# A change to a kernel

A Trainium2 kernel in raw Bass. Each change is traced through the code before it is run; then its result is given, and at the end why.

## The inputs

From the reference program:

~~~python
D_MODEL = 2048
BATCH = 1
SEQ = 512
DEPTH = 2
GRID_W = 64
HEAD_DIM = 128
A_HEADS = 8
A_KV_HEADS = 2
B_HEADS = 4
B_Q_LORA = 512
B_KV_LORA = 256
B_NOPE = 128
B_ROPE = 64
B_V = 128
C_HEADS = 4
WIN_ROWS = 8
WIN_COLS = 16
D_MIX = A_HEADS * HEAD_DIM + B_HEADS * B_V + C_HEADS * HEAD_DIM
Q_BLOCK = 128
ROPE_THETA = 10000.0
NORM_EPS = 1e-6
IN_SPLITS = (
    A_HEADS * HEAD_DIM,
    A_KV_HEADS * HEAD_DIM,
    A_KV_HEADS * HEAD_DIM,
    A_HEADS * HEAD_DIM,
    B_Q_LORA,
    B_KV_LORA,
    B_ROPE,
    B_HEADS * B_V,
    C_HEADS * HEAD_DIM,
    C_HEADS * HEAD_DIM,
    C_HEADS * HEAD_DIM,
    C_HEADS * HEAD_DIM,
)
D_IN = sum(IN_SPLITS)
D_MIX_2 = D_MODEL
EPS = 1e-6
SWA_HEAD_DIM = 64
SWA_HEADS = D_MIX_2 // 2 // SWA_HEAD_DIM
SWA_KV_HEADS = 4
SWA_GROUP = SWA_HEADS // SWA_KV_HEADS
SWA_WIDTH = SWA_HEADS * SWA_HEAD_DIM
SWA_KV_WIDTH = SWA_KV_HEADS * SWA_HEAD_DIM
WINDOW = 128
ROT_DIM = SWA_HEAD_DIM // 4
ROPE_THETA_2 = 500000.0
SG_GROUPS = 8
def setup_inputs(seed=0):
    out = dict(first_inputs(seed))
    for name, value in second_inputs(seed + 1).items():
        if name != "x":
            out[name + "_2"] = value
    return out
def setup_inputs(seed=0):
    import zlib
    import numpy as np
    out = dict(_drawn_inputs(seed))
    spreads = {}
    factors = {'b_mod_2': 4.894,
     'g_post_2': 4.7,
     'swa_sinks_2': 37.338,
     'sg_b_2': 4.845,
     'sg_ln_g_2': 8.0,
     'sg_ln_b_2': 47.18,
     'gla_b_gate_2': 6.691,
     'gla_norm_g_2': 5.774}
    for name, (base, spread) in spreads.items():
        noise = np.random.default_rng([zlib.crc32(name.encode()), seed]).standard_normal(out[name].shape)
        drawn = base * np.exp(spread * noise) if base else spread * noise
        out[name] = __import__('jax').numpy.asarray(drawn.astype(out[name].dtype))
    for name, factor in factors.items():
        out[name] = (out[name] * factor).astype(out[name].dtype)
    return out
~~~

## The kernel

This version passes the check below. Parts that the changes do not touch are left out, as marked.

~~~python
from contextlib import ExitStack
import numpy as np
import concourse.bass as bass
from concourse import mybir
F32 = mybir.dt.float32
F32R = mybir.dt.float32r
I32 = mybir.dt.int32
ALU = mybir.AluOpType
ACT = mybir.ActivationFunctionType
AX = mybir.AxisListType
P = 128
SEQ = 512
TT = SEQ // P
DM = 2048
KC = DM // P
PW = 512
ND = KC // 2
RS, RH = 2, 4
NOUT = DM // PW
NIN, NIN2 = 12, 11
NINS = NIN, NIN2
NP, NP2 = NIN + NOUT, NIN2 + NOUT
# ... lines 23 to 25 left out
B_Q, B_KV, B_NOPE, B_ROPE, B_V = 512, 256, 128, 64, 128
# ... lines 27 to 29 left out
B_CKV_W = B_KV + B_ROPE
# ... lines 31 to 38 left out
MASKED = -1e30
S_H, S_KV, S_D, ROT = 16, 4, 64, 16
S_SC = S_D ** -0.5
# ... lines 42 to 47 stand in the diff
class Count:
    def __init__(self, sem, per, credit=0):
        self.sem, self.per, self.credit = sem, per, credit
        self.made = 0
    def at(self, blk, l, n):
        return l * self.per[blk] + (self.credit + n + (2 * self.per[0] if blk else 0))
# ... lines 54 to 58 left out
def tables():
    t = np.arange(SEQ)
    row, col = t // GRID_W, t % GRID_W
    def axial(width):
        n = width // 2
# ... lines 64 to 71 left out
        return np.ascontiguousarray(out.reshape(2, TT, P, width).transpose(2, 0, 1, 3))
# ... lines 73 to 78 left out
def tables_2():
# ... lines 80 to 89 left out
    for n in range(LEVELS):
        half = CHUNK >> (n + 1)
        m = t // (2 * half) * (2 * half) + half - 1
        sums[:, n, :] = ((u > m) & (u <= t)) | ((u > t) & (u <= m))
        masks[:, n, :] = (u // (2 * half) == t // (2 * half)) & (u // half % 2 == 0) & (t // half % 2 == 1)
# ... lines 95 to 100 left out
def build(nc, io, only_first=False):
    with ExitStack() as ctx:
# ... lines 103 to 106 left out
        sb_at = {}
        def sb(name, shape, dt=F32, at=None):
            size = int(np.prod(shape[1:])) * 4
            offset = place[0] if at is None else at
            t = nc.alloc_sbuf_tensor_at(name, shape, dt, offset=offset, align_bytes=4)
            if at is None:
                sb_at[name] = offset
                place[0] += size
                assert place[0] <= base + arena_bytes, (name, place[0] - base)
            return t
# ... lines 117 to 122 left out
        whi = sb("whi", [P, RH, 2, PW], F32R)
        wlo = sb("wlo", [P, RH, 2, PW], F32R)
        zone_at = place[0]
# ... lines 126 to 132 stand in the diff
        rows = sb("rows", [P, P])
        cols = sb("cols", [P, 96])
        csil = sb("csil", [P, KC])
        ctmp = sb("ctmp", [P, KC])
        ones = sb("ones", [P, 2])
# ... lines 138 to 144 left out
        wmod_at = sb_at["wmod"]
# ... lines 146 to 154 left out
        mv = sb("mv", [P, TT, 2], at=wmod_at + 2304)
        decay = sb("decay", [P, 2, 8], at=wmod_at + 2336)
        es = sb("es", [P, 4], at=wmod_at + 2400)
# ... lines 158 to 163 stand in the diff
            size = int(np.prod(shape))
            names = "abcd"[:len(shape)]
            v = of[:, first:first + size]
            if len(shape) == 1:
                return v
            return v.rearrange(f"p ({' '.join(names)}) -> p {' '.join(names)}",
                               **{n: s for n, s in zip(names, shape)})
        xs = view(0, TT, DM)
# ... lines 172 to 175 left out
        bank = [ctx.enter_context(nc.psum_tensor(f"bank{i}", [P, 512], F32)) for i in range(8)]
        LIN, JOB, OUTB, SCORE, TURN = bank[0:4], bank[0:2], bank[2:4], bank[4:6], bank[6:8]
# ... lines 178 to 180 left out
        MSUM = bank[7]
        rpb_dram = nc.dram_tensor("rpb_pad", (2 * C_H * RPB_R, RPB_P), F32, kind="Internal").ap()
# ... lines 183 to 188 left out
        def count(name, per1, per2=None, credit=0):
            return Count(sem(name), (per1, per1 if per2 is None else per2), credit)
# ... lines 191 to 198 left out
        w_landed = [count(f"w_landed{s}", 16 * NP * ND // RS, 16 * NP2 * ND // RS) for s in range(RS)]
        hi_done = count("hi_done", NP * ND, NP2 * ND)
        lo_done = count("lo_done", NP * ND, NP2 * ND, credit=RS)
        w_used = count("w_used", NP * (ND - 1), NP2 * (ND - 1), credit=RH - 1)
        lin_done = count("lin_done", NP * TT, NP2 * TT, credit=1)
        lin_free = [count(f"lin_free{t}", NP, NP2, credit=1) for t in range(TT)]
        xp_done = count("xp_done", 2 * KC)
        xp_hi = count("xp_hi", 2 * KC)
        xp_free = count("xp_free", 2 * KC, credit=4)
        J1, J2 = 46, 39
        job_done = count("job_done", J1, J2)
        job_ev = count("job_ev", J1, J2, credit=2)
        score_done = count("score_done", UNITS)
        max_done = count("max_done", UNITS)
        exp_done = count("exp_done", UNITS, credit=2)
        turn_done = count("turn_done", UNITS, credit=4)
        pt_done = count("pt_done", UNITS, credit=2)
        pv_done = count("pv_done", UNITS, credit=4)
        fin_done = count("fin_done", UNITS, credit=2)
        sq_done = count("sq_done", TT + TT * NOUT, TT + TT * NOUT)
        tanh_done = count("tanh_done", 16, 16)
        prep = count("prep", 15, 18, credit=TT)
# ... lines 221 to 242 left out
        ajob_ev = count("ajob_ev", 0, 17, credit=2)
# ... lines 244 to 252 left out
        end_in = count("end_in", 16, 16)
        gain_in = count("gain_in", 16, 16 * 3)
        x_saved = count("x_saved", 16 * TT)
# ... lines 256 to 262 stand in the diff
        aside = {}
        def apart(eng):
            if eng not in aside:
                aside[eng] = sem(f"aside{len(aside)}")
            eng.sem_inc(aside[eng], 1)
        block = ctx.enter_context(nc.Block())
        qT_c, kT_c, v_c = view(ZT, C_H, SEQ), view(ZK, C_H, SEQ), view(ZV, TT, PW)
        g_c = view(ZQ, C_H, GM, GRID_W)
        q_a, kv_a = view(ZQ, TT, A_H * HD), view(ZV, TT, 2 * A_KV * HD)
        qT_a, kT_a = view(ZT, 4, SEQ), view(ZK, A_KV, SEQ)
        cq_b, ckv_b = view(ZQ, TT, B_Q), view(ZV, TT, B_CKV_W)
        wuq, wukv = view(PP, 4, 768), view(ZK, 2, 1024)
# ... lines 275 to 294 left out
        BR_C = dict(name="C", first=0, heads=C_H, scores=scores_c, v=lambda h, kt: v_c[:, kt, h * HD:(h + 1) * HD],
                    y=Y_C, j0=1)
        BR_A = dict(name="A", first=16, heads=A_H, scores=scores_a,
                    v=lambda h, kt: kv_a[:, kt, (A_KV + h // 4) * HD:(A_KV + h // 4 + 1) * HD], y=0, j0=9)
        BR_B = dict(name="B", first=48, heads=B_H, scores=scores_b, v=lambda h, kt: v_b[:, kt, h * HD:(h + 1) * HD],
                    y=Y_B, j0=19)
        def turn_job(srcs, width, dst, scale=1.0):
            return ("turn", srcs, width, dst, scale)
# ... lines 303 to 313 left out
        JOBS_B1 = [turn_job([cq_b[:, t, tok(r)] for t in range(TT)], P, cqT[:, r, :], cols[:, B_QC + r:B_QC + r + 1])
# ... lines 315 to 317 left out
                  [turn_job([ckv_b[:, t, B_KV:B_CKV_W] for t in range(TT)], B_ROPE, kpT[0:B_ROPE, :])]
# ... lines 319 to 330 left out
        qT_s, kT_s = view(ZT, 4, SEQ), view(ZK, S_KV, SEQ)
# ... lines 332 to 336 left out
        BR_S = dict(name="S", first=0, heads=S_H, scores=scores_s, y=0, j0=1, blk=1,
# ... lines 338 to 350 left out
        qk_g, vv_g = view(ZV, TT, 2, G_H * G_DK), view(ZK, TT, G_H * G_DV)
# ... lines 352 to 374 left out
        def _(sp):
            def double(blk, l, p, j, w, col, width=PW):
                sp.wait_ge(lo_done.sem, lo_done.at(blk, l, p * ND + j + 1 - RS))
                apart(sp)
# ... lines 379 to 398 stand in the diff
            for t in range(TT):
                sp.dma_start(Y[:, t, :], x_in[:, t, :]).then_inc(boot_x[t], 16)
            sp.wait_ge(boot_pe, 1)
            with sp.Fori(0, 2) as l:
                sp.dma_start(rows[0:KC, :], io["norm_pre"][bass.ds(l, 1), :].rearrange("o (k p) -> (o k) p", p=P))\
                  .then_inc(small_in.sem, 16)
                sp.dma_start(rows[KC:KC + 4, :], io["b_q_norm"][bass.ds(l, 1), :].rearrange("o (k p) -> (o k) p", p=P))\
# ... lines 406 to 412 stand in the diff
                sp.wait_ge(g_built.sem, g_built.at(0, l, 16 * 2 * C_H))
                apart(sp)
# ... lines 415 to 421 stand in the diff
                apart(sp)
                sp.dma_start(view(PP + 3072, 2 * TT * HD), io["rope_a"].rearrange("p a t d -> p (a t d)"))\
                  .then_inc(a_in.sem, 16)
# ... lines 425 to 431 stand in the diff
                apart(sp)
                sp.dma_start(view(PP, 4, 768), io["b_w_uq"][bass.ds(l, 1)].rearrange("o (k p) n -> p (o k) n", p=P))\
                  .then_inc(b_in.sem, 16)
                sp.dma_start(view(ZK, 2, 1024), io["b_w_ukv"][bass.ds(l, 1)].rearrange("o (k p) n -> p (o k) n", p=P))\
# ... lines 436 to 438 left out
                in_panel(l, 10, B_CKV0, B_CKV_W)
                in_panel(l, 11, B_G0)
                out_panel(0, l, NIN, io["w_out"], 0, LEAD)
                sp.wait_ge(fin_done.sem, fin_done.at(0, l, UNITS))
                apart(sp)
                spread(view(ZT, DM), io["norm_post"][bass.ds(l, 1), :], gain_in)
                out_panel(0, l, NIN, io["w_out"], LEAD)
# ... lines 446 to 452 stand in the diff
            sp.wait_ge(mod_added.sem, mod_added.at(0, 2, 0))
            apart(sp)
# ... lines 455 to 460 left out
            def rows_in(first, src):
                n = src.shape[-1] // P
                sp.dma_start(rows[first:first + n, :], src.rearrange("o (k p) -> (o k) p", p=P)).then_inc(small_in.sem, 16)
            with sp.Fori(0, 2) as l:
                one = bass.ds(l, 1)
                sp.wait_ge(job_ev.sem, job_ev.at(1, l, 0))
                apart(sp)
# ... lines 468 to 474 left out
                apart(sp)
# ... lines 476 to 478 left out
                with sp.Fori(0, 3) as p:
                    for j in range(ND):
                        double(1, l, p, j, io["w_in_2"], p * PW)
                with sp.Fori(3, 7) as p:
# ... lines 483 to 487 left out
                apart(sp)
# ... lines 489 to 494 left out
                with sp.Fori(8, 11) as p:
# ... lines 496 to 498 left out
                apart(sp)
                sp.dma_start(gsum, io["gla_sums"]).then_inc(gla_in.sem, 16)
                sp.dma_start(gmasks, io["gla_masks"]).then_inc(gla_in.sem, 16)
                out_panel(1, l, NIN2, io["w_out_2"], 0, LEAD)
                sp.wait_ge(prep.sem, prep.at(1, l, Y_READY + 1))
                apart(sp)
                spread(view(ZT, DM), mod_dram[one, 2 * DM:3 * DM], gain_in)
                spread(view(ZV, DM), io["b_mod_2"][one, 2 * DM:3 * DM], gain_in)
                spread(view(ZK, DM), io["g_post_2"][one, :], gain_in)
                out_panel(1, l, NIN2, io["w_out_2"], LEAD)
                sp.wait_ge(x_saved.sem, x_saved.at(1, l, 16 * TT))
                apart(sp)
                sp.dma_start(xs, x_dram).then_inc(end_in.sem, 16)
                with sp.Fori(NIN2 + 1, NP2) as p:
                    out_panel(1, l, p, io["w_out_2"])
            sp.wait_ge(x_saved.sem, x_saved.at(1, 2, 16 * TT))
            apart(sp)
        @block.tensor
        def _(pe):
            def panel(blk, l, p, width=PW, src=None, n0=0):
                if src is not None:
# ... lines 520 to 525 stand in the diff
                        hi_w, lo_w = whi[:, j % RH, a, 0:width], wlo[:, j % RH, a, 0:width]
                        if src is not None:
                            pe.wait_ge(xp_free.sem, xp_free.at(blk, l, n0 + k + 1))
                            if k + 4 < KC:
                                turns(blk, l, n0, k + 4, src)
                        for t in range(TT):
                            if k == 0:
                                pe.wait_ge(lin_free[t].sem, lin_free[t].at(blk, l, p))
                            out = LIN[t][:, 0:width]
                            hi_x, lo_x = act_hi[:, k, tok(t)], act_lo[:, k, tok(t)]
                            pe.matmul(out, hi_x, lo_w, start=(k == 0), stop=False)
                            pe.matmul(out, hi_x, hi_w, start=False, stop=False)
                            mm = pe.matmul(out, lo_x, hi_w, start=False, stop=(k == KC - 1))
                            if k == KC - 1:
                                mm.then_inc(lin_done.sem, 1)
                    if j < ND - 1:
                        mm.then_inc(w_used.sem, 1)
            def turns(blk, l, n0, k, src):
                if src is xs and k % (KC // 2) == 0:
                    pe.wait_ge(prep.sem, prep.at(blk, l, XS_READY + (2 * k // KC + 1) * TT))
                pe.wait_ge(xp_free.sem, xp_free.at(blk, l, n0 + k + 1 - 4))
                for t in range(TT):
                    tr = pe.transpose(XP[k % 4][:, tok(t)], src[:, t, tok(k)], ident[:, :])
                tr.then_inc(xp_done.sem, 1)
            def job(blk, l, n, jb):
                kind, parts, width, dst, scale = jb
                pe.wait_ge(job_ev.sem, job_ev.at(blk, l, n + 1 - 2))
                apart(pe)
                if kind == "turn":
                    for t, src in enumerate(parts):
                        mm = pe.transpose(JOB[n % 2][0:width, t * src.shape[0]:(t + 1) * src.shape[0]], src,
                                          ident[0:src.shape[0], 0:src.shape[0]])
                else:
                    for r, (lhs, rhs) in enumerate(parts):
                        mm = pe.matmul(JOB[n % 2][0:lhs.shape[-1], 0:width], lhs, rhs, start=(r == 0), stop=(r == len(parts) - 1))
                mm.then_inc(job_done.sem, 1)
            def score(blk, l, br, i):
                u = br["first"] + i
# ... lines 564 to 569 left out
            def turn(blk, l, br, i):
                u = br["first"] + i
# ... lines 572 to 576 left out
            def pv(blk, l, br, i):
                u = br["first"] + i
# ... lines 579 to 585 left out
            def attention(blk, l, br, early=None):
# ... lines 587 to 594 left out
                    if i >= 3:
                        pv(blk, l, br, i - 3)
                pe.wait_ge(fin_done.sem, fin_done.at(blk, l, br["first"] + n))
# ... lines 598 to 607 stand in the diff
            pe.sem_inc(w_used.sem, w_used.credit)
            pe.sem_inc(mod_sum.sem, mod_sum.credit)
            pe.sem_inc(lin_done.sem, lin_done.credit)
            pe.sem_inc(turn_done.sem, turn_done.credit)
            pe.sem_inc(pv_done.sem, pv_done.credit)
# ... lines 613 to 615 left out
            pe.wait_ge(boot_dve, 1)
            with pe.Fori(0, 2) as l:
                pe.wait_ge(small_in.sem, small_in.at(0, l, 48))
# ... lines 619 to 639 stand in the diff
                    job(0, l, j0 + n, jb)
                def next_queries(h):
                    if h + 1 < A_H:
# ... lines 643 to 653 stand in the diff
                    job(0, l, n, jb)
                    n += 1
                pe.wait_ge(b_in.sem, b_in.at(0, l, 48))
# ... lines 657 to 661 left out
                for jb in JOBS_B3:
                    job(0, l, n, jb)
                    n += 1
# ... lines 665 to 673 stand in the diff
                    mm = pe.matmul(OUTB[n % 2][:, c:c + w], lhs, rhs, start=True, stop=True)
                mm.then_inc(ajob_done.sem, 1)
            def decay_sums(l, n, level, pr):
                ajob(l, n, [(gsum[:, level, :], la[:, 2 * pr + i, :], i * 256, 256) for i in range(2)])
            def level_turns(l, g, level, t):
# ... lines 679 to 683 left out
                for w in range(2):
                    for hp in range(2):
                        src = qk_g[:, t, w, tok(hp)] if level == LEVELS else qke[:, s % 2, t % 2, w, tok(hp)]
                        mm = pe.transpose(TURN[g % 2][:, tok(2 * w + hp)], src, ident[:, :])
                mm.then_inc(gt_done.sem, 1)
            def level_scores(l, g):
# ... lines 690 to 694 left out
                for hp in range(2):
                    for e in range(2):
                        half = slice(e * G_DK, (e + 1) * G_DK)
                        mm = pe.matmul(LEVEL[g % 2][e][:, tok(hp)], qkT[half, g % 2, 2 + hp, :], qkT[half, g % 2, hp, :],
                                       start=True, stop=True)
                mm.then_inc(gs_done.sem, 1)
            def gla(l):
# ... lines 702 to 722 left out
                for c in range(7):
                    t, half = c // 2, slice(c % 2 * CHUNK, (c % 2 + 1) * CHUNK)
                    pe.wait_ge(job_ev.sem, job_ev.at(1, l, 32 + c + 1 - 2))
                    apart(pe)
                    for hp in range(2):
                        for e in range(2):
                            h = 2 * hp + e
                            mm = pe.matmul(JOB[c % 2][e * G_DK:(e + 1) * G_DK, tok(hp)],
                                           kt_g[half, t, h * G_DK:(h + 1) * G_DK], vv_g[half, t, tok(h)],
# ... lines 732 to 762 left out
            with pe.Fori(0, 2) as l:
# ... lines 764 to 782 left out
                with pe.Fori(7, 11) as p:
                    panel(1, l, p)
# ... lines 785 to 798 left out
                panel(1, l, NIN2, src=Y, n0=KC)
                apart(pe)
                with pe.Fori(NIN2 + 1, NP2) as p:
                    panel(1, l, p)
        @block.scalar
        def _(act):
            def split_hi(blk, l, p, j, width=PW):
# ... lines 806 to 808 left out
                act.activation(whi[:, j % RH, :, 0:width], stage[:, j % RS, :, 0:width], ACT.Copy)\
                   .then_inc(hi_done.sem, 1)
            def panel(blk, l, p, take, width=PW, after=True, next_width=PW, between=None, turned=None):
                if turned:
                    for k in range(2 * LEAD):
                        turned(k)
                for j in range(LEAD, ND):
                    split_hi(blk, l, p, j, width)
                    if turned:
                        turned(2 * j)
                        turned(2 * j + 1)
                    if between:
                        between(j)
                if after:
                    for j in range(LEAD):
                        split_hi(blk, l, p + 1, j, next_width)
                if take:
                    take(l, p)
            def take_copy(dst, width=PW, blk=0):
                def go(l, p):
                    for t in (0, 2):
                        act.wait_ge(lin_done.sem, lin_done.at(blk, l, p * TT + t + 1))
                        act.activation(dst(t, p), LIN[t][:, 0:width], ACT.Copy).then_inc(lin_free[t].sem, 1)
                return go
            def take_tanh(blk=0):
                def go(l, p):
                    for t in range(TT):
# ... lines 836 to 838 left out
                        act.activation(tanh_tmp[:, t % 2, :], LIN[t][:, :], ACT.Tanh, scale=0.5)\
                           .then_inc(tanh_done.sem, 1)
                return go
            def mod_row_out(l, p):
                act.wait_ge(mod_sum.sem, mod_sum.at(0, l, p + 1))
                act.wait_ge(mod_row.sem, mod_row.at(0, l, 16 * p))
                act.activation(mrow[:, :], MSUM[0:1, :], ACT.Copy).then_inc(mod_ev.sem, 1)
                act.wait_ge(mod_ev.sem, mod_ev.at(0, l, p + 1))
# ... lines 847 to 853 stand in the diff
                    if blk == 0:
                        act.wait_ge(boot_x[t], 16)
                    act.dma_start(x_dram[:, t, :], Y[:, t, :]).then_inc(x_saved.sem, 16)
                    act.activation(xs[:, t, :], Y[:, t, :], ACT.Square, accum_out=ss[:, t:t + 1])\
# ... lines 858 to 871 left out
            def exp(blk, l, br, i):
                u = br["first"] + i
                act.wait_ge(max_done.sem, max_done.at(blk, l, u + 1))
                act.wait_ge(turn_done.sem, turn_done.at(blk, l, u + 1 - 4))
                kw = dict(bias=nmx[:, u % 4, 1:2])
                if br["name"] == "A":
                    kw["scale"] = rsq[:, i % 4, i // 4:i // 4 + 1]
                elif br["name"] != "B":
                    kw["scale"] = -1.0
                w = P * len(tiles_of(br, i))
                act.activation(probs[:, u % 4, 0:w], SCORE[u % 2][:, 0:w], ACT.Exp, accum_out=sm[:, u % 4:u % 4 + 1], **kw)\
# ... lines 883 to 886 left out
            def take_turn(blk, l, br, i):
                u = br["first"] + i
# ... lines 889 to 899 left out
            def out_panel(blk, l, p, after, turned=None):
                panel(blk, l, p, None, after=after, turned=turned)
# ... lines 902 to 908 stand in the diff
            act.sem_inc(ajob_ev.sem, ajob_ev.credit)
            act.sem_inc(mod_row.sem, mod_row.credit)
            act.sem_inc(pt_done.sem, pt_done.credit)
            act.wait_ge(boot_pe, 1)
            act.activation(ctmp[:, :], JOB[0][:, 0:KC], ACT.Tanh, scale=0.5).then_inc(boot_act, 1)
            with act.Fori(0, 2) as l:
# ... lines 915 to 918 left out
                in_panel(l, 0, take_copy(lambda t, p: view(0, TT, PW)[:, t, :]), turned=turned_hi(0, l, 0, cols))
                in_panel(l, 1, take_copy(lambda t, p: view(2048, TT, PW)[:, t, :]))
# ... lines 921 to 930 stand in the diff
                in_panel(l, 10, take_copy(lambda t, p: ckv_b[:, t, :], B_CKV_W), width=B_CKV_W)
# ... lines 932 to 940 stand in the diff
                    if j == 5:
                        act.wait_ge(angles_done.sem, angles_done.at(1, l, 1))
# ... lines 943 to 945 left out
            def gelu_between(l):
                def go(j):
# ... lines 948 to 954 left out
                    if j % 2 == 0:
                        act.activation(gelu_tmp, x.rearrange("p t n -> p (t n)"), ACT.Square).then_inc(gelu_act.sem, 1)
# ... lines 957 to 988 left out
            with act.Fori(0, 2) as l:
# ... lines 990 to 993 left out
                panel(1, l, 0, take_copy(lambda t, p: q_s[:, t, 0:PW], blk=1), turned=turned_mod(l))
                panel(1, l, 1, take_copy(lambda t, p: q_s[:, t, PW:2 * PW], blk=1), between=sines(l))
                panel(1, l, 2, take_copy(lambda t, p: kv_s[:, t, :], blk=1))
                with act.Fori(3, 7) as p:
                    panel(1, l, p, take_tanh(1))
                act.wait_ge(sink_in.sem, sink_in.at(1, l, 16))
                attention(1, l, BR_S)
                with act.Fori(7, 9) as p:
                    panel(1, l, p, take_copy(lambda t, p: zone[:, bass.ds(ZQ + (p - 7) * 2048 + t * PW, PW)], blk=1))
                panel(1, l, 9, take_copy(lambda t, p: view(ZV, TT, PW)[:, t, :], blk=1), between=gelu_between(l))
# ... lines 1004 to 1017 left out
        def _(dve):
            def split_lo(blk, l, p, j, width=PW):
# ... lines 1020 to 1023 left out
                dve.tensor_tensor(wlo[:, j % RH, :, 0:width], stage[:, j % RS, :, 0:width],
                                  whi[:, j % RH, :, 0:width].bitcast(F32), ALU.subtract).then_inc(lo_done.sem, 1)
            def panel(blk, l, p, take, width=PW, after=True, next_width=PW, between=None, turned=None):
                if turned:
                    for k in range(2 * LEAD):
                        turned(k)
                for j in range(LEAD, ND):
                    split_lo(blk, l, p, j, width)
                    if turned:
                        turned(2 * j)
                        turned(2 * j + 1)
                    if between:
                        between(j)
                if after:
                    for j in range(LEAD):
                        split_lo(blk, l, p + 1, j, next_width)
                if take:
                    take(l, p)
            def take_copy(dst, width=PW, blk=0):
                def go(l, p):
                    for t in (1, 3):
                        dve.wait_ge(lin_done.sem, lin_done.at(blk, l, p * TT + t + 1))
                        dve.tensor_copy(dst(t, p), LIN[t][:, 0:width]).then_inc(lin_free[t].sem, 1)
# ... lines 1047 to 1055 left out
            def rsqrt(blk, l, n, width):
                v, y, a = (nv[:, i, 0:n] for i in range(3))
                dve.wait_ge(dve_link.sem, dve_link.now(blk, l))
                dve.tensor_scalar(v, ss[:, 0:n], 1.0 / width, EPS, ALU.mult, ALU.add).then_inc(dve_link.next(), 1)
# ... lines 1060 to 1062 left out
                dve.tensor_scalar(y.bitcast(I32), a.bitcast(I32), -1, 0x5F3759DF, ALU.mult, ALU.add).then_inc(dve_link.next(), 1)
                for i in range(3):
# ... lines 1065 to 1070 left out
                    dve.scalar_tensor_tensor(out=out, in0=a, scalar=1.5, in1=y, op0=ALU.add, op1=ALU.mult).then_inc(dve_link.next(), 1)
# ... lines 1072 to 1096 left out
            def take_job(blk, l, n, jb):
                kind, parts, width, dst, scale = jb
                dve.wait_ge(job_done.sem, job_done.at(blk, l, n + 1))
                if kind == "turn":
                    src = JOB[n % 2][0:width, 0:sum(s.shape[0] for s in parts)]
                else:
                    src = JOB[n % 2][:, 0:width]
                if isinstance(scale, float) and scale == 1.0:
                    dve.tensor_copy(dst, src).then_inc(job_ev.sem, 1)
                else:
                    dve.tensor_scalar(dst, src, scale, None, ALU.mult).then_inc(job_ev.sem, 1)
            def row_max(blk, l, br, i):
# ... lines 1109 to 1112 left out
                if br["name"] == "C":
                    bias = g_c[:, h, 6 - 2 * t:14 - 2 * t, :].rearrange("p m k -> p (m k)")
                    apart(dve)
                    dve.tensor_tensor_reduce(s, s, bias, 1.0, 3.0e38, ALU.add, ALU.min, nm).then_inc(max_done.sem, 1)
# ... lines 1117 to 1120 left out
                elif br["name"] == "S":
                    w = P * len(tiles_of(br, i))
                    apart(dve)
                    dve.tensor_tensor_reduce(s[:, 0:w], s[:, 0:w], band[:, 2 * P - w:2 * P], 1.0, sinks[:, h:h + 1],
                                             ALU.add, ALU.min, nm).then_inc(max_done.sem, 1)
                else:
                    dve.tensor_reduce(nm, s, AX.X, ALU.max, negate=True).then_inc(max_done.sem, 1)
            def finish(blk, l, br, i):
# ... lines 1129 to 1132 left out
                if br["name"] == "S":
                    total = den[:, u % 4:u % 4 + 1]
                    dve.tensor_tensor(total, sm[:, u % 4:u % 4 + 1], es[:, u % 4:u % 4 + 1], ALU.add).then_inc(dve_link.next(), 1)
# ... lines 1136 to 1150 left out
            def out_panel(blk, l, p, after, between=None, turned=None):
                panel(blk, l, p, None, after=after, between=between, turned=turned)
                for t in range(TT):
                    dve.wait_ge(sq_done.sem, sq_done.at(blk, l, TT + (p - NINS[blk]) * TT + t + 1))
                    dve.tensor_tensor(Y[:, t, bass.ds((p - NINS[blk]) * PW, PW)], LIN[t][:, :],
                                      zone[:, bass.ds(ZT + (p - NINS[blk]) * PW, PW)], ALU.mult).then_inc(lin_free[t].sem, 1)
            def residual(blk, l):
                dve.tensor_reduce(ss[:, 0:TT], ss[:, TT:TT + TT * NOUT].rearrange("p (t q) -> p t q", t=TT), AX.X, ALU.add).then_inc(dve_link.next(), 1)
                rsqrt(blk, l, TT, DM)
                dve.wait_ge(end_in.sem, end_in.at(blk, l, 16))
                for t in range(TT):
                    dve.scalar_tensor_tensor(out=Y[:, t, :], in0=Y[:, t, :], scalar=rs[:, t:t + 1], in1=xs[:, t, :],
                                             op0=ALU.mult, op1=ALU.add).then_inc(prep.sem, 1)
# ... lines 1164 to 1175 left out
            def a_sums(l, t):
# ... lines 1177 to 1186 left out
                dve.tensor_reduce(ss[:, t * nh:(t + 1) * nh], sq, AX.X, ALU.add).then_inc(dve_link.next(), 1)
# ... lines 1188 to 1223 left out
            def b_between(l):
                junk = view(ZT + 1024, PW)
                def go(j):
                    if j == 2:
                        for t in range(TT):
                            dve.wait_ge(lin_free[t].sem, lin_free[t].at(0, l, 11))
                        for t in range(TT):
                            for x, o in ((cq_b[:, t, :], 0), (ckv_b[:, t, 0:B_KV], TT)):
                                dve.tensor_tensor_reduce(junk[:, 0:x.shape[-1]], x, x, float(B_Q // x.shape[-1]), 0.0,
                                                         ALU.mult, ALU.add, ss[:, o + t:o + t + 1]).then_inc(dve_link.next(), 1)
# ... lines 1234 to 1247 left out
            dve.sem_inc(lo_done.sem, lo_done.credit)
            for c in lin_free:
                dve.sem_inc(c.sem, c.credit)
            for c in (xp_free, job_ev, fin_done, prep):
                dve.sem_inc(c.sem, c.credit)
            dve.wait_ge(boot_act, 1)
            dve.scalar_tensor_tensor(out=csil[:, :], in0=ctmp[:, :], scalar=1.0, in1=JOB[0][:, 0:KC],
                                     op0=ALU.add, op1=ALU.mult).then_inc(boot_dve, 1)
# ... lines 1256 to 1323 left out
            def angles(l):
# ... lines 1325 to 1327 left out
                def go(j):
# ... lines 1329 to 1351 left out
                    dve.tensor_scalar(cosine, prod, -1.0, np.pi / 2, ALU.mult, ALU.add).then_inc(angles_done.sem, 1)
                return go
            def swa_rope(l):
# ... lines 1355 to 1360 left out
                for x, n, o in ((q_s, S_H, 0), (kv_s[:, :, 0:S_KV * S_D], S_KV, 2048)):
# ... lines 1362 to 1371 left out
                    if n == S_H:
                        dve.tensor_tensor(x2, t3, t4, ALU.add).then_inc(dve_link.next(), 1)
                dve.wait_ge(dve_link.sem, dve_link.now(1, l))
                dve.tensor_tensor(x2, t3, t4, ALU.add).then_inc(prep.sem, 1)
            def gelu_between(l):
                def go(j):
# ... lines 1378 to 1384 left out
                    if j % 2 == 0:
                        dve.tensor_scalar(gelu_tmp, gelu_tmp, GELU_A, 1.0, ALU.mult, ALU.add).then_inc(dve_link.next(), 1)
# ... lines 1387 to 1425 left out
            def spatial(l):
# ... lines 1427 to 1432 left out
                for n in range(4):
                    dve.wait_ge(job_done.sem, job_done.at(1, l, 23 + n + 1))
                    for i in range(2):
                        g = 2 * n + i
                        tmp = view(PP + (n % 2) * PW + i * 256, TT, SG_C)
                        src = JOB[(23 + n) % 2][:, i * 256:(i + 1) * 256].rearrange("p (t c) -> p t c", t=TT)
# ... lines 1439 to 1450 left out
            def gla(l):
                dve.wait_ge(job_done.sem, job_done.at(1, l, 28))
                dve.tensor_copy(cgT[0:G_RANK, :], JOB[1][0:G_RANK, :]).then_inc(job_ev.sem, 1)
                for pr in range(2):
                    dve.wait_ge(job_done.sem, job_done.at(1, l, 28 + pr + 1))
                    dve.tensor_tensor(lg[:, pr * 512:(pr + 1) * 512].rearrange("p (t n) -> p t n", t=2),
                                      JOB[pr % 2][:, :].rearrange("p (t n) -> p t n", t=2),
                                      over(gate_b, 2), ALU.add).then_inc(job_ev.sem, 1)
# ... lines 1459 to 1528 left out
                for t in range(TT):
# ... lines 1530 to 1533 left out
                    for e in range(2):
                        half = og[:, t, :, :].rearrange("p (h e) v -> p h e v", e=2)[:, :, e, :]
# ... lines 1536 to 1544 left out
                    dve.tensor_reduce(ss[:, t * G_H:(t + 1) * G_H], osq, AX.X, ALU.add).then_inc(dve_link.next(), 1)
# ... lines 1546 to 1555 left out
            with dve.Fori(0, 2) as l:
# ... lines 1557 to 1560 left out
                dve.tensor_tensor(cols[:, 32:48], cols[:, 32:48], cols[:, 64:80], ALU.add).then_inc(dve_link.next(), 1)
                dve.tensor_tensor(cols[:, 16:32], cols[:, 16:32], cols[:, 48:64], ALU.add).then_inc(dve_link.next(), 1)
                dve.tensor_scalar(bias_c[:, :], cols[:, 80:88], 0.5, None, ALU.mult).then_inc(dve_link.next(), 1)
                dve.wait_ge(dve_link.sem, dve_link.now(1, l))
                dve.scalar_tensor_tensor(out=cols[:, 0:16], in0=cols[:, 32:48], scalar=1.0, in1=cols[:, 0:16],
                                         op0=ALU.add, op1=ALU.mult).then_inc(dve_link.next(), 1)
# ... lines 1567 to 1569 left out
                panel(1, l, 0, take_copy(lambda t, p: q_s[:, t, 0:PW], blk=1), turned=turned_mod(l))
                panel(1, l, 1, take_copy(lambda t, p: q_s[:, t, PW:2 * PW], blk=1), between=angles(l))
                panel(1, l, 2, take_copy(lambda t, p: kv_s[:, t, :], blk=1))
                dve.wait_ge(x_saved.sem, x_saved.at(1, l, 16 * TT))
                panel(1, l, 3, take_gate(lambda p: 0, lambda p: 0, 1), between=lambda j: swa_rope(l) if j == 4 else None)
                with dve.Fori(4, 7) as p:
                    panel(1, l, p, take_gate(lambda p: (p - 3) * PW, lambda p: p - 3, 1))
# ... lines 1577 to 1586 left out
                with dve.Fori(7, 9) as p:
                    panel(1, l, p, take_copy(lambda t, p: zone[:, bass.ds(ZQ + (p - 7) * 2048 + t * PW, PW)], blk=1))
                panel(1, l, 9, take_copy(lambda t, p: view(ZV, TT, PW)[:, t, :], blk=1), between=gelu_between(l))
                panel(1, l, 10, take_copy(lambda t, p: vv_g[:, t, :], blk=1), between=norm_between(l))
# ... lines 1591 to 1595 left out
                def gains(j):
                    if j == ND - 1:
                        g = view(ZT, DM)
                        dve.wait_ge(gain_in.sem, gain_in.at(1, l, 48))
                        dve.tensor_tensor(g, g, view(ZV, DM), ALU.add).then_inc(dve_link.next(), 1)
                        dve.wait_ge(dve_link.sem, dve_link.now(1, l))
                        dve.tensor_tensor(g, g, view(ZK, DM), ALU.mult).then_inc(dve_link.next(), 1)
                        dve.wait_ge(dve_link.sem, dve_link.now(1, l))
                out_panel(1, l, NIN2, True, gains, turned=turned_lo(1, l, KC, 0.5))
                with dve.Fori(NIN2 + 1, NP2 - 1) as p:
                    out_panel(1, l, p, True)
                out_panel(1, l, NP2 - 1, False)
# ... lines 1608 to 1610 left out
        def _(pool):
            pool.sem_inc(mod_used.sem, mod_used.credit)
            pool.memset(ident[:, :], 0.0).then_inc(boot_pool, 1)
            pool.memset(ones[:, :], 1.0).then_inc(boot_pool, 1)
            pool.memset(view(ZV, RPB_P + 1), 0.0).then_inc(boot_pool, 4)
            pool.wait_ge(boot_pool, 6)
            pool.affine_select(out=ident[:, :], in_=ident[:, :], compare_op=ALU.not_equal, fill=1.0,
                               base=0, pattern=[[-1, P]], channel_multiplier=1).then_inc(boot_pool, 1)
# ... lines 1619 to 1639 stand in the diff
                    for rr in range(2):
                        src = bass.AP(tensor=rpb_dram.tensor,
                                      offset=((l * C_H + h) * RPB_R + 1 - rr) * RPB_P + GRID_W - 1,
                                      ap=[[RPB_P, GM], [-1, GRID_W], [1, GRID_W]])
                        pool.dma_start(g_dram[l, rr * GRID_W:(rr + 1) * GRID_W, h].rearrange("c m k -> m c k"), src)\
                            .then_inc(g_built.sem, 16)
# ... lines 1646 to 1659 stand in the diff
                    if level == 0:
                        continue
                    n = pr * 12 + (level - 1) * 2 + i
# ... lines 1663 to 1666 left out
                    pool.tensor_tensor(acc, acc, stmp[:, g % 2, :, :], ALU.add).then_inc(ga_done.sem, 1)
INPUTS = ["x", "norm_pre", "norm_post", "w_in", "a_q_norm", "a_k_norm", "b_q_norm", "b_kv_norm", "b_w_uq", "b_w_ukv",
          "c_rpb", "w_out", "c_2", "positions_2", "w_mod_2", "b_mod_2", "g_pre_2", "g_post_2", "w_in_2", "w_out_2",
# ... lines 1670 to 1680 left out
    io = {name: nc.dram_tensor(f"in_{name}", a.shape, mybir.dt.from_np(a.dtype), kind="ExternalInput").ap()
          for name, a in arrays.items()}
# ... lines 1683 to 1686 left out
~~~

## The check

Each version is built for the chip and then run in the instruction-level simulator with its race detector on. The run must end, and the outputs must be finite and agree with the reference within bounds. A version can fail by a data race, a semaphore race, a deadlock, NaN or inf, wrong values, a read of memory that it has not written, or a refusal by the build. The simulator fills memory that was never written with NaN and refuses most reads of bytes that still belong to an earlier tile.

## Change 1, to the kernel above

~~~diff
--- before.py
+++ after.py
@@ -42,6 +42,8 @@
 SG_G, SG_C = 8, 64
 G_H, G_DK, G_DV, G_RANK, CHUNK = 4, 64, 128, 16, 64
 LEVELS = 6
+MOD_STEPS = (2, 2, 2, 1, 2, 2, 2, 1)
+MOD_AT = {2: 0, 3: 1, 4: 2, 5: 3, 6: 4, 7: 5, 8: 6, 9: 7, 10: 8, 11: 9, 13: 10, 14: 11}
 CUM, TAIL = LEVELS, LEVELS + 1
 SU0, CG0, Z0 = 1536, 3584, 3600
 GELU_A, GELU_B = 0.044715, 0.7978845608028654
@@ -126,7 +128,7 @@
         zone = sb("zone", [P, 14336])
         wmod = sb("wmod", [P, 2, PW])
         mprod = sb("mprod", [P, PW])
-        macc = sb("macc", [P, PW])
+        macc = sb("macc", [P, 2, PW])
         mrow = sb("mrow", [1, PW])
         ident = sb("ident", [P, P])
         gmask = sb("gmask", [P, GRID_W])
@@ -158,6 +160,7 @@
         cgw = sb("cgw", [P, KC, G_RANK], at=wmod_at + 2432)
         cgw_hi = sb("cgw_hi", [P, KC, G_RANK], F32R, at=sb_at["mprod"])
         cgw_lo = sb("cgw_lo", [P, KC, G_RANK], F32R, at=sb_at["mprod"] + 4 * KC * G_RANK)
+        junk = sb("junk", [P, PW], at=sb_at["macc"])
         den = sb("den", [P, 4], at=wmod_at + 2416)
         PP, ZQ, ZT, ZK, ZV = 0, 4096, 8192, 10240, 12288
         def view(first, *shape, of=zone):
@@ -256,7 +259,7 @@
         mod_landed = [count(f"mod_landed{s}", 16 * NIN * KC // 2, 0) for s in range(2)]
         mod_used = count("mod_used", NIN * KC, 0, credit=2)
         mod_added = count("mod_added", NIN * KC, 0)
-        mod_sum = count("mod_sum", NIN, 0, credit=1)
+        mod_sum = count("mod_sum", NIN, 0, credit=2)
         mod_ev = count("mod_ev", NIN, 0, credit=1)
         mod_row = count("mod_row", 16 * NIN, 0, credit=1)
         dve_link = count("dve_link", DVE_LINKS1, DVE_LINKS2)
@@ -379,20 +382,24 @@
                 src = w[bass.ds(l, 1), 2 * j * P:(2 * j + 2) * P, bass.ds(col, width)]
                 sp.dma_start(stage[:, j % RS, :, 0:width], src.rearrange("o (a p) n -> p (o a) n", p=P))\
                   .then_inc(w_landed[j % RS].sem, 16)
-            def mod_double(l, p, j):
-                for k in (2 * j, 2 * j + 1):
-                    sp.wait_ge(mod_used.sem, mod_used.at(0, l, p * KC + k + 1 - 2))
+            def mod_tiles(l, p, j):
+                first = p * sum(MOD_STEPS) + sum(MOD_STEPS[0:j])
+                for m in range(first, min(first + MOD_STEPS[j], NIN * KC)):
+                    q, k = m // KC, m % KC
+                    sp.wait_ge(mod_used.sem, mod_used.at(0, l, m + 1 - 2))
                     apart(sp)
-                    src = io["w_mod_2"][bass.ds(l, 1), k * P:(k + 1) * P, bass.ds(p * PW, PW)]
+                    src = io["w_mod_2"][bass.ds(l, 1), k * P:(k + 1) * P, q * PW:(q + 1) * PW]
                     sp.dma_start(wmod[:, k % 2, :], src.rearrange("o p n -> (o p) n"))\
                       .then_inc(mod_landed[k % 2].sem, 16)
             def in_panel(l, p, col, width=PW):
                 for j in range(ND):
                     double(0, l, p, j, io["w_in"], col, width)
-                    mod_double(l, p, j)
+                    mod_tiles(l, p, j)
             def out_panel(blk, l, p, w, first=0, last=ND):
                 for j in range(first, last):
                     double(blk, l, p, j, w, (p - NINS[blk]) * PW)
+                    if blk == 0:
+                        mod_tiles(l, p, j)
             def spread(dst, src, landed):
                 sp.dma_start(dst, src.broadcast_to([P, src.shape[-1]])).then_inc(landed.sem, 16)
             sp.dma_start(rows[0:KC, :], io["c_2"].rearrange("o (k p) -> (o k) p", p=P)).then_inc(boot_dma, 16)
@@ -406,7 +413,7 @@
                   .then_inc(small_in.sem, 16)
                 sp.dma_start(rows[KC + 4:KC + 6, :], io["b_kv_norm"][bass.ds(l, 1), :].rearrange("o (k p) -> (o k) p", p=P))\
                   .then_inc(small_in.sem, 16)
-                with sp.Fori(0, 2) as p:
+                for p in range(2):
                     in_panel(l, p, C_Q0 + p * PW)
                 sp.wait_ge(xp_done.sem, xp_done.at(0, l, KC))
                 apart(sp)
@@ -415,7 +422,7 @@
                 sp.dma_start(gmask[:, :], io["near_mask"]).then_inc(g_in.sem, 16)
                 sp.dma_start(view(ZQ, C_H * GM * GRID_W),
                              g_dram[bass.ds(l, 1)].rearrange("o p h m k -> (o p) (h m k)")).then_inc(g_in.sem, 16)
-                with sp.Fori(2, 4) as p:
+                for p in range(2, 4):
                     in_panel(l, p, C_Q0 + p * PW)
                 in_panel(l, 4, 0)
                 sp.wait_ge(fin_done.sem, fin_done.at(0, l, 16))
@@ -425,7 +432,7 @@
                 for n, name in enumerate(("a_q_norm", "a_k_norm")):
                     src = io[name][bass.ds(l, 1), :]
                     sp.dma_start(view(PP + 2560 + n * HD, HD), src.broadcast_to([P, HD])).then_inc(a_in.sem, 16)
-                with sp.Fori(5, 9) as p:
+                for p in range(5, 9):
                     in_panel(l, p, (p - 4) * PW)
                 in_panel(l, 9, B_CQ0)
                 sp.wait_ge(fin_done.sem, fin_done.at(0, l, 48))
@@ -446,7 +453,7 @@
                 sp.wait_ge(x_saved.sem, x_saved.at(0, l, 16 * TT))
                 apart(sp)
                 sp.dma_start(xs, x_dram).then_inc(end_in.sem, 16)
-                with sp.Fori(NIN + 1, NP) as p:
+                for p in range(NIN + 1, NP):
                     out_panel(0, l, p, io["w_out"])
             sp.wait_ge(mod_row.sem, mod_row.at(0, 2, 0))
             apart(sp)
@@ -520,6 +527,8 @@
                     for k in range(4):
                         turns(blk, l, n0, k, src)
                 for j in range(ND):
+                    if blk == 0 and j == 2 and p in MOD_AT:
+                        mod_row_sum(l, MOD_AT[p])
                     pe.wait_ge(lo_done.sem, lo_done.at(blk, l, p * ND + j + 1))
                     for a in range(2):
                         k = 2 * j + a
@@ -598,10 +607,7 @@
             def mod_row_sum(l, p):
                 pe.wait_ge(mod_added.sem, mod_added.at(0, l, (p + 1) * KC))
                 pe.wait_ge(mod_ev.sem, mod_ev.at(0, l, p))
-                pe.matmul(MSUM[0:1, :], ones[:, 0:1], macc[:, :], start=True, stop=True).then_inc(mod_sum.sem, 1)
-            def in_panel(l, p, width=PW, **kw):
-                panel(0, l, p, width, **kw)
-                mod_row_sum(l, p)
+                pe.matmul(MSUM[0:1, :], ones[:, 0:1], macc[:, p % 2, :], start=True, stop=True).then_inc(mod_sum.sem, 1)
             def banks_free(l, panels, blk=0):
                 for t in range(TT):
                     pe.wait_ge(lin_free[t].sem, lin_free[t].at(blk, l, panels))
@@ -619,21 +625,20 @@
                 pe.wait_ge(lin_free[0].sem, lin_free[0].at(0, l, 0))
                 job(0, l, 0, turn_job([rows[0:KC + 6, :]], P, None))
                 pe.wait_ge(job_ev.sem, job_ev.at(0, l, 1))
-                in_panel(l, 0, src=xs)
-                apart(pe)
-                with pe.Fori(1, 4) as p:
-                    in_panel(l, p)
+                pe.wait_ge(mod_ev.sem, mod_ev.at(0, l, 0))
+                panel(0, l, 0, src=xs)
+                for p in range(1, 4):
+                    panel(0, l, p)
                 banks_free(l, 4)
-                pe.wait_ge(mod_ev.sem, mod_ev.at(0, l, 4))
+                pe.wait_ge(mod_ev.sem, mod_ev.at(0, l, 2))
                 for n, jb in enumerate(JOBS_C):
                     job(0, l, BR_C["j0"] + n, jb)
                 pe.wait_ge(job_ev.sem, job_ev.at(0, l, BR_C["j0"] + 8))
                 attention(0, l, BR_C)
-                apart(pe)
-                with pe.Fori(4, 9) as p:
-                    in_panel(l, p)
+                for p in range(4, 9):
+                    panel(0, l, p)
                 banks_free(l, 9)
-                pe.wait_ge(mod_ev.sem, mod_ev.at(0, l, 9))
+                pe.wait_ge(mod_ev.sem, mod_ev.at(0, l, 7))
                 pe.wait_ge(prep.sem, prep.at(0, l, A_READY + 1))
                 j0 = BR_A["j0"]
                 for n, jb in enumerate(JOBS_AK + JOBS_AQ[0:1]):
@@ -643,11 +648,11 @@
                         job(0, l, j0 + 3 + h, JOBS_AQ[h + 1])
                     pe.wait_ge(job_ev.sem, job_ev.at(0, l, j0 + 3 + h))
                 attention(0, l, BR_A, next_queries)
-                in_panel(l, 9)
-                in_panel(l, 10, B_CKV_W)
-                in_panel(l, 11)
+                panel(0, l, 9)
+                panel(0, l, 10, B_CKV_W)
+                panel(0, l, 11)
                 banks_free(l, NIN)
-                pe.wait_ge(mod_ev.sem, mod_ev.at(0, l, NIN))
+                pe.wait_ge(mod_ev.sem, mod_ev.at(0, l, 10))
                 pe.wait_ge(prep.sem, prep.at(0, l, BTM_READY + 1))
                 n = BR_B["j0"]
                 for jb in JOBS_B1:
@@ -665,9 +670,9 @@
                 pe.wait_ge(job_ev.sem, job_ev.at(0, l, n))
                 attention(0, l, BR_B)
                 panel(0, l, NIN, src=Y, n0=KC)
-                apart(pe)
-                with pe.Fori(NIN + 1, NP) as p:
+                for p in range(NIN + 1, NP):
                     panel(0, l, p)
+            pe.wait_ge(mod_ev.sem, mod_ev.at(0, 2, 0))
             def ajob(l, n, parts):
                 pe.wait_ge(ajob_ev.sem, ajob_ev.at(1, l, n + 1 - 2))
                 for lhs, rhs, c, w in parts:
@@ -847,7 +852,9 @@
                 act.dma_start(mod_dram[bass.ds(l, 1), bass.ds(p * PW, PW)], mrow[:, :]).then_inc(mod_row.sem, 16)
             def in_panel(l, p, take, **kw):
                 panel(0, l, p, take, **kw)
-                mod_row_out(l, p)
+                if p in MOD_AT:
+                    if p in MOD_AT:
+                        mod_row_out(l, MOD_AT[p])
             def square_sums(blk, l):
                 for t in range(TT):
                     act.wait_ge(prep.sem, prep.at(blk, l, t + 1 - TT))
@@ -902,7 +909,8 @@
                 for t in range(TT):
                     act.wait_ge(sq_done.sem, sq_done.at(blk, l, TT + (p - NINS[blk]) * TT + t - 1))
                     act.wait_ge(lin_done.sem, lin_done.at(blk, l, p * TT + t + 1))
-                    act.activation((mprod, macc)[t % 2][:, :], LIN[t][:, :], ACT.Square,
+                    spare = view(ZK + t % 2 * PW, PW) if blk == 0 else (mprod, junk)[t % 2][:, :]
+                    act.activation(spare, LIN[t][:, :], ACT.Square,
                                    accum_out=ss[:, bass.ds(TT + t * NOUT + p - NINS[blk], 1)]).then_inc(sq_done.sem, 1)
             act.sem_inc(exp_done.sem, exp_done.credit)
             act.sem_inc(mod_ev.sem, mod_ev.credit)
@@ -921,10 +929,10 @@
                 in_panel(l, 2, take_copy(lambda t, p: v_c[:, t, :]))
                 in_panel(l, 3, take_tanh())
                 attention(0, l, BR_C)
-                with act.Fori(4, 6) as p:
+                for p in range(4, 6):
                     in_panel(l, p, take_copy(lambda t, p: zone[:, bass.ds(ZQ + t * 1024 + (p - 4) * PW, PW)]))
                 in_panel(l, 6, take_copy(lambda t, p: kv_a[:, t, :]))
-                with act.Fori(7, 9) as p:
+                for p in range(7, 9):
                     in_panel(l, p, take_tanh())
                 attention(0, l, BR_A)
                 in_panel(l, 9, take_copy(lambda t, p: cq_b[:, t, :]), next_width=B_CKV_W)
@@ -932,9 +940,10 @@
                 in_panel(l, 11, take_tanh())
                 attention(0, l, BR_B)
                 out_panel(0, l, NIN, True, turned=turned_hi(0, l, KC, 0.5))
-                with act.Fori(NIN + 1, NP - 1) as p:
-                    out_panel(0, l, p, True)
-                out_panel(0, l, NP - 1, False)
+                for p in range(NIN + 1, NP):
+                    out_panel(0, l, p, p < NP - 1)
+                    if p in MOD_AT:
+                        mod_row_out(l, MOD_AT[p])
             act.wait_ge(mod_row.sem, mod_row.at(0, 2, 0))
             def sines(l):
                 def go(j):
@@ -1619,21 +1628,21 @@
             pool.dma_start(rpb_pad[0:2 * C_H * RPB_R, 48:48 + RPB_C],
                            io["c_rpb"].rearrange("l h r c -> (l h r) c")).then_inc(boot_rpb, 16)
             pool.wait_ge(boot_dve, 2)
-            def mod_panel(l, p):
+            def mod_panel(l, p, ring):
                 for k in range(KC):
                     m = p * KC + k
                     pool.wait_ge(mod_landed[k % 2].sem, mod_landed[k % 2].at(0, l, 16 * (p * (KC // 2) + k // 2 + 1)))
                     if k == 0:
-                        pool.wait_ge(mod_sum.sem, mod_sum.at(0, l, p))
+                        pool.wait_ge(mod_sum.sem, mod_sum.at(0, l, p - 1))
                     apart(pool)
                     pool.tensor_scalar(mprod[:, :], wmod[:, k % 2, :], csil[:, k:k + 1], 0.0, ALU.mult, ALU.add)\
                         .then_inc(mod_used.sem, 1)
                     pool.wait_ge(mod_used.sem, mod_used.at(0, l, m + 1))
                     apart(pool)
                     if k == 0:
-                        pool.tensor_copy(macc[:, :], mprod[:, :]).then_inc(mod_added.sem, 1)
+                        pool.tensor_copy(macc[:, ring, :], mprod[:, :]).then_inc(mod_added.sem, 1)
                     else:
-                        pool.tensor_tensor(macc[:, :], macc[:, :], mprod[:, :], ALU.add).then_inc(mod_added.sem, 1)
+                        pool.tensor_tensor(macc[:, ring, :], macc[:, ring, :], mprod[:, :], ALU.add).then_inc(mod_added.sem, 1)
                     pool.wait_ge(mod_added.sem, mod_added.at(0, l, m + 1))
             def bias_tiles(l):
                 for h in range(C_H):
@@ -1646,14 +1655,16 @@
             for l in range(2):
                 pool.wait_ge(prep.sem, prep.at(0, l, 0))
                 apart(pool)
-                mod_panel(l, 0)
+                mod_panel(l, 0, 0)
                 if l == 0:
                     pool.wait_ge(boot_rpb, 16)
                     pool.dma_start(rpb_dram, rpb_pad[0:2 * C_H * RPB_R, :]).then_inc(boot_rpb, 16)
                     pool.wait_ge(boot_rpb, 32)
                 bias_tiles(l)
-                with pool.Fori(1, NIN) as p:
-                    mod_panel(l, p)
+                mod_panel(l, 1, 1)
+                with pool.Fori(1, NIN // 2) as half:
+                    for ring in range(2):
+                        mod_panel(l, 2 * half + ring, ring)
             with pool.Fori(0, 2) as l:
                 for g in range(4 * (LEVELS + 1)):
                     pr, level, i = g // (2 * LEVELS + 2), g // 2 % (LEVELS + 1), g % 2
~~~

### Trace

1. The diff in order, without judgement.
- Constants: `MOD_STEPS` (sum 14) and `MOD_AT` (panel to row: 2..11 give 0..9, 13 gives 10, 14 gives 11).
- `macc` becomes `[P, 2, PW]`; `junk` is a `[P, PW]` name over `macc`'s first half.
- `mod_sum` credit goes 1 to 2.
- SP: `mod_tiles` replaces `mod_double`, runs in block-0 `out_panel` too, and loops become Python loops.
- PE: `mod_row_sum` moves into `panel` at `j == 2`, reads `macc[:, p % 2, :]`, and the `mod_ev` counts become 0, 2, 7, 10, then `at(0, 2, 0)`.
- ACT: `mod_row_out` runs only for panels in `MOD_AT`; the square's discarded output goes to `view(ZK + t % 2 * PW, PW)` in block 0.
- Pool: `mod_panel` takes `ring`; row 1 is peeled off, then `Fori(1, 6)` does two rows per trip.

2. Does `mod_tiles` load each tile exactly once? Panel p starts at 14p; the offsets per j are 0-1, 2-3, 4-5, 6, 7-8, 9-10, 11-12, 13. Panel 0 loads 0..13, panel 7 loads 98..111, panel 13 starts at 182 and `min(..., NIN * KC)` stops it at 192. Panels 14 and 15 start at 196 and 210, so their ranges are empty. Total 192 per layer, which matches `mod_used` and 96 per `mod_landed` slot. KC is even, so k % 2 alternates with m.

3. Slot reuse: SP waits `mod_used.at(0, l, m + 1 - 2)`, value 192l + 2 + m - 1, so tile m-2 has been read. In layer 1, tile 0 needs 193, which is tile 190 of layer 0, the last user of slot 0. Pool waits for `16 * (p * 8 + k // 2 + 1)` on the slot's semaphore, a full count. The next DMA on that semaphore is issued only after this wait and use, so two in-flight DMAs cannot mix counts. Closed.

4. Is the `macc` ring safe? Pool waits `mod_sum.at(0, l, p - 1)` = 12l + 2 + p - 1. Rows 0 and 1 need 1 and 2, met by PE's `sem_inc(mod_sum.sem, mod_sum.credit)`. Row 2 needs 3: row 0 summed. Row 11 needs 12: row 9 summed. Layer 1 row 0 needs 13: row 10 of layer 0, the last reader of half 0. Pool's half is row parity: `2 * half + ring` for half 1..5 gives 2..11. PE reads `p % 2`. ACT's wait `at(0, l, p + 1)` includes the same credit, so it means row p itself. The form int times loop expression already stands in `16 * (p * ...)`. Closed.

5. Bank 7 is `MSUM` and `TURN[1]`; the definition of `XP` is left out and may cover it. PE writes row r only after `mod_ev.at(0, l, r)`, so row r-1 is out.
- Before attention C, panels 2 and 3 have produced rows 0 and 1; the wait is for 2.
- Before A, panels 4..8 have produced rows 2..6; the wait is for 7.
- Before B, panels 9..11 have produced rows 7..9; the wait is for 10.
- Panel 12's turns follow B, with nothing pending in bank 7. Panel 13's row sum follows panel 12's `xp_free` waits for every k.
- Layer 1 panel 0 waits `mod_ev.at(0, 1, 0)`, all 12 rows out; block 1 starts behind `at(0, 2, 0)`.
- After each attention, PE has waited `fin_done` for all units, which follows the transposes' evacuation through the `pt_done` and `pv` chain; the bodies of that chain are partly left out.
The row sum has `start=True` in a different bank from the open `LIN` groups. The Trainium skill, PSUM page, says a first matmul clears bits only over its own bank's written quadrants, so those groups keep their sums.

6. Can SP block on a tile whose release needs later SP work? Tile 16r+2 needs row r started, hence row r-2 summed at PE panel r, j=2.
- r=2: tile 34, SP panel 2 j=3; PE needs only doubles 0 and 1 of panel 2, already issued.
- r=3: tile 50, panel 3 j=4; needs row 1 at panel 3 j=2 and row 0 out, which ACT does after its panel 2.
- r=4: tile 66, panel 4 j=5; PE reaches panel 4 after attention C, whose `g_in` data SP issued before panel 2.
- r=5: tile 82, panel 5 j=6.
- r=6: tile 98, panel 7 j=0; needs PE panel 6.
- r=8: tile 130, panel 9 j=2; needs panel 8.
- r=11: tile 178, panel 12 j=5; needs row 9 at panel 11.
All point backwards.

7. The opposite direction: does PE at a row sum need tiles SP cannot reach? PE stopped at panel P, j=2 still lets SP run several doubles ahead: `RS` is 2 and `RH` is 4. Row P-2 ends at tile 16P-17. For P=8 that is 111, the last of panel 7. P=9: 127, panel 9 j=0. P=10: 143, panel 10 j=1. P=11: 159, offset 5, panel 11 j=2, after `double(11, 2)`, which needs only lo of j=0. P=13: 175, panel 12 j=4. P=14: 191, panel 13 j=5. SP's waits for `fin_done` 16, 48 and UNITS precede none of the tiles those attentions need: rows 1, 6 and 9 end at tiles 31, 111 and 159. No cycle.

8. Does ACT stall? `mod_row_out(l, MOD_AT[p])` comes after panel p's take, when PE has passed j=2 of that panel. It precedes attention C, A and B in ACT's code, so PE's waits are met. Row 10 is out before ACT splits the rest of panel 14, and PE reaches j=2 there with two lo pieces. The doubled `if` changes nothing. Layer 1's Pool waits for `prep` of layer 0's residual; SP has issued all of layer 0 by then.

9. The new write to `ZK`, floats 10240..11263. What is live there? Block 0 out panels use `view(ZT, DM)` at 8192..10239, and `xs` at 0..8191; neither meets it. `wukv` and any B operand there are read by PE jobs and attention B; ACT waits `lin_done` of panel 12, which PE reaches after attention B and its `fin_done` wait. Later DVE writes of `kT_c` follow its `sq_done` waits. Reuse of one half within ACT is held by the `t - 1` wait. Lines 275 to 294, placing other B views, are left out, but attention is finished whichever view lies there.

10. Would Pool now collide with squares in `mprod` or `macc`? Block 0 squares no longer touch them. Block 1 uses `mprod` and `junk`, after SP, PE and ACT waits that end block 0's rows. `wmod` is now written during panels 12 and 13; its printed aliases `mv`, `decay`, `es`, `den`, `cgw` serve block 1, whose SP loads wait for `mod_added.at(0, 2, 0)`. Lines 146 to 154 are left out.

11. Python tests such as `p in MOD_AT` need integers: PE, SP and ACT block-0 panels are all plain loops now, and block 1 stops at `blk == 0`. PE's removed `apart` calls stood before `Fori` loops that are gone. Space grows by 2048 bytes per partition; the arena total cannot be formed.

12. No fault is found. The riskiest access is the row-sum matmul into bank 7 inside a panel, closed by `mod_ev` waits 2, 7 and 10 before the attentions; next is the `ZK` discard, closed by `lin_done` after attention B. What remains is unseen aliases and the arena size. The forecast is a pass.

Verdict before the run: it passes the check (chance of passing: 85 in 100).

### Result

The version passed the check.

## Why change 1 passed

A near version deadlocked:

~~~text
DeadlockException: Deadlock detected!
simulate(): machine quiescent with 40 timeline(s) still parked — deadlock:
  core 0 I-12992: parked on SemWait { wait: SyncWait { sync_type: semaphore, id: 112, ant_name: Some("w_landed1"), wait_mode: sem_ge_reg, wait_value: None, wait_reg: Some("Activation_tmp_12983") }, receive_overhead_ns: 4 }
  core 0 I-1550: parked on SemWait { wait: SyncWait { sync_type: semaphore, id: 169, ant_name: Some("mod_used"), wait_mode: sem_ge_reg, wait_value: None, wait_reg: Some("SP_tmp_1547") }, receive_overhead_ns: 0 }
[cut]
~~~

From that version to this one:

~~~diff
--- before.py
+++ after.py
@@ -44,5 +44,5 @@
 LEVELS = 6
 MOD_STEPS = (2, 2, 2, 1, 2, 2, 2, 1)
-MOD_AT = {2: 0, 3: 1, 4: 2, 5: 3, 7: 4, 8: 5, 9: 6, 10: 7, 11: 8, 13: 9, 14: 10, 15: 11}
+MOD_AT = {2: 0, 3: 1, 4: 2, 5: 3, 6: 4, 7: 5, 8: 6, 9: 7, 10: 8, 11: 9, 13: 10, 14: 11}
 CUM, TAIL = LEVELS, LEVELS + 1
 SU0, CG0, Z0 = 1536, 3584, 3600
@@ -639,5 +639,5 @@
                     panel(0, l, p)
                 banks_free(l, 9)
-                pe.wait_ge(mod_ev.sem, mod_ev.at(0, l, 6))
+                pe.wait_ge(mod_ev.sem, mod_ev.at(0, l, 7))
                 pe.wait_ge(prep.sem, prep.at(0, l, A_READY + 1))
                 j0 = BR_A["j0"]
@@ -653,5 +653,5 @@
                 panel(0, l, 11)
                 banks_free(l, NIN)
-                pe.wait_ge(mod_ev.sem, mod_ev.at(0, l, 9))
+                pe.wait_ge(mod_ev.sem, mod_ev.at(0, l, 10))
                 pe.wait_ge(prep.sem, prep.at(0, l, BTM_READY + 1))
                 n = BR_B["j0"]
@@ -854,5 +854,6 @@
                 panel(0, l, p, take, **kw)
                 if p in MOD_AT:
-                    mod_row_out(l, MOD_AT[p])
+                    if p in MOD_AT:
+                        mod_row_out(l, MOD_AT[p])
             def square_sums(blk, l):
                 for t in range(TT):
@@ -942,5 +943,6 @@
                 for p in range(NIN + 1, NP):
                     out_panel(0, l, p, p < NP - 1)
-                    mod_row_out(l, MOD_AT[p])
+                    if p in MOD_AT:
+                        mod_row_out(l, MOD_AT[p])
             act.wait_ge(mod_row.sem, mod_row.at(0, 2, 0))
             def sines(l):
~~~

The easiest place to break is the coupling of SP's interleaved loads to PE's row sums. SP issues `double(0, l, p, j, ...)` and then `mod_tiles(l, p, j)` in one order. A tile wait that needs a later double closes a cycle.

Row 6 starts at tile 96. Tile 98, the first of panel 7 at j=0 (14*7 = 98), waits `mod_used` 99 in layer 0, so Pool must have used tile 96. Pool's row 6 waits `mod_sum.at(0, l, p - 1)`, value 7, so row 4 must be summed.

In this version `6: 4` sums row 4 at panel 6, j=2. All of panel 6's doubles are already issued, so SP is released.

The near version had `7: 4`. PE could sum row 4 only after panel 7's j=0 and j=1, and `double` for j=1 stood behind the blocked tile 98. The message fits: an `SP_tmp` wait on `mod_used`, and an `Activation_tmp` wait on `w_landed1`, the slot of odd j. That these are tile 98 and panel 7's j=1 is likely, since the message prints neither panel nor tile. The rule comes from the code: each row sum must be reachable with the doubles SP issued before the tile that needs it. The `mod_ev` counts 7 and 10 follow the new map.

On a chip. No chip run of this version is shown, and a pass in the simulator leaves that open.

The trace in hindsight. The forecast was right. Step 6 decided it: "r=6: tile 98, panel 7 j=0; needs PE panel 6" is exactly the place where the near version stops. Step 6 leaves out r=7, 9 and 10. Recounted, they are tile 114 (panel 8 j=1, row 5 at panel 7), tile 146 (panel 10 j=3, row 7 at panel 9) and tile 162 (panel 11 j=4, row 8 at panel 10), and all close. Step 12 ranks bank 7 and the `ZK` write above this coupling, though step 6 holds the tightest margin. Steps 5, 9, 10 and 11 leaned on left-out lines (`XP`, the attention bodies, other views, arena size). The pass settles those doubts for the check only.

To carry over. When loads for a side computation are interleaved into a weight stream on one issuing queue, find for each buffer-ring reuse the first tile that waits on a consumer, and check that the consumer needs no weight load issued after that tile.
